# A change to a kernel

A Trainium2 kernel in Tile for eight cores. Each change is traced through the code before it is run; then its result is given, and at the end why.

## The inputs

From the reference program:

~~~python
D_MODEL = 1024
BATCH = 1
SEQ = 1024
DEPTH = 1
CHUNK = 64
Q_BLOCK = 128
SB_HEADS = 8
SB_HEAD_DIM = 64
SB_WIDTH = SB_HEADS * SB_HEAD_DIM
CA_HEADS = 8
CA_HEAD_DIM = 64
CA_WIDTH = CA_HEADS * CA_HEAD_DIM
CA_LEFT_CHUNKS = 8
CA_BAND = (CA_LEFT_CHUNKS + 1) * CHUNK
CA_PAD = CA_LEFT_CHUNKS * CHUNK
REL_CLIP = 128
N_REL = 2 * REL_CLIP + 1
IN_COLS = 3 * SB_WIDTH + 3 * CA_WIDTH + 2 * D_MODEL
PEER_HEADS = 8
PEER_N_KEYS = 128
PEER_N_EXPERTS = PEER_N_KEYS * PEER_N_KEYS
PEER_QUERY_DIM = 256
PEER_HALF = PEER_QUERY_DIM // 2
PEER_TOPK = 16
PEER_TOKEN_BLOCK = 128
RMS_EPS = 1e-6
NEG_INF = -1e30
kernel_name = "hybrid_stickbreak_chunkattn_peer"
_drawn_inputs = setup_float32
def setup_float32(seed: int = 0) -> dict:
    key = jax.random.key(0)
    ks = jax.random.split(key, 16)
    f32 = jnp.float32
    nrm = lambda k, shape, s: jax.random.normal(k, shape, f32) * s
    return {
        "x": nrm(ks[0], (BATCH, SEQ, D_MODEL), 1.0),
        "norm_mix": 1.0 + nrm(ks[1], (DEPTH, D_MODEL), 0.02),
        "w_in": nrm(ks[2], (DEPTH, D_MODEL, IN_COLS), D_MODEL ** -0.5),
        "w_sb_proj": nrm(ks[3], (DEPTH, SB_WIDTH, D_MODEL), SB_WIDTH ** -0.5),
        "w_ca_proj": nrm(ks[4], (DEPTH, CA_WIDTH, D_MODEL), CA_WIDTH ** -0.5),
        "ca_rel_bias": nrm(ks[5], (DEPTH, CA_HEADS, N_REL), 0.5),
        "w_out": nrm(ks[6], (DEPTH, D_MODEL, D_MODEL), D_MODEL ** -0.5),
        "norm_ffn": 1.0 + nrm(ks[7], (DEPTH, D_MODEL), 0.02),
        "peer_w_query": nrm(ks[8], (DEPTH, D_MODEL, PEER_HEADS * PEER_QUERY_DIM), D_MODEL ** -0.5),
        "peer_sub_keys": nrm(ks[9], (DEPTH, PEER_HEADS, 2, PEER_N_KEYS, PEER_HALF), PEER_HALF ** -0.5),
        "peer_u": nrm(ks[10], (DEPTH, PEER_N_EXPERTS, D_MODEL), D_MODEL ** -0.5),
        "peer_v": nrm(ks[11], (DEPTH, PEER_N_EXPERTS, D_MODEL), 0.5),
        "norm_final": 1.0 + nrm(ks[12], (D_MODEL,), 0.02),
    }
def setup_float32(seed=0):
    import zlib
    import numpy as np
    out = dict(_drawn_inputs(seed))
    spreads = {}
    factors = {}
    for name, (base, spread) in spreads.items():
        noise = np.random.default_rng([zlib.crc32(name.encode()), seed]).standard_normal(out[name].shape)
        drawn = base * np.exp(spread * noise) if base else spread * noise
        out[name] = __import__('jax').numpy.asarray(drawn.astype(out[name].dtype))
    for name, factor in factors.items():
        out[name] = (out[name] * factor).astype(out[name].dtype)
    return out
def setup_inputs():
    return {k: jnp.asarray(v).astype(jnp.bfloat16) for k, v in setup_float32(0).items()}
~~~

## The kernel

This version passes the check below.

~~~python
import concourse.bass as bass
from concourse import mybir
P = 128
BF = mybir.dt.bfloat16
F32 = mybir.dt.float32
I32 = mybir.dt.int32
ACT = mybir.ActivationFunctionType
OP = mybir.AluOpType
AX = mybir.AxisListType
GROUPS = [list(range(8))]
EPS = 1e-6
NEG = -1e30
RECTS = [(0, 1, 16), (1, 1, 8), (2, 2, 5), (4, 4, 3), (8, 8, 1)]
NCAND = sum(na * nb for _, na, nb in RECTS)
def input_shard_spec():
    ax = ("core_a", "core_b", "hbm")
    return {
        "peer_u": (None, ax, None),
        "peer_v": (None, ax, None),
        "ca_rel_bias": (None, ax, None),
    }
def kernel(tc, ins, outs):
    nc = tc.nc
    with tc.sbuf_pool(name="sb", bufs=1) as sb, tc.psum_pool(name="ps", bufs=1) as ps, tc.tile_pool(
        name="dr", bufs=1, space=bass.MemoryType.DRAM
    ) as dr:
        _body(tc, nc, sb, ps, dr, ins, outs)
class Arena:
    def __init__(self, pool):
        self.pool, self.top = pool, 0
    def take(self, nbytes):
        off = self.top
        self.top += (nbytes + 31) // 32 * 32
        return off
def _body(tc, nc, sb, ps, dr, ins, outs):
    V, S, T, G = nc.vector, nc.scalar, nc.tensor, nc.gpsimd
    arena = Arena(sb)
    def at(off, shape, dt, name):
        return sb.tile(shape, dt, name=name, offset=off)
    def new(shape, dt, name):
        n = 1
        for s in shape[1:]:
            n *= s
        return at(arena.take(n * mybir.dt.size(dt)), shape, dt, name)
    def bank(name, shape=None, dt=F32):
        return ps.tile(shape or [P, 512], dt, name=name, tag="bank", bufs=8)
    def sm(name, shape, dt):
        return bank(name, shape, dt)
    HF = [slice(0, 512), slice(512, 1024)]
    PE_, ACT_, DVE_ = mybir.EngineType.PE, mybir.EngineType.Activation, mybir.EngineType.DVE
    K = 1024
    A32 = arena.take(32 * K)
    B32 = arena.take(32 * K)
    C32 = arena.take(32 * K)
    D32 = arena.take(32 * K)
    E18 = arena.take(18 * K)
    F8 = arena.take(8 * K)
    H8 = arena.take(8 * K)
    R24 = arena.take(24 * K)
    epst = new([P, 2], F32, "epst")
    G.memset(epst[:], EPS)
    def sqrt_table():
        S.activation(out=epst[:, 1:2], in_=epst[:, 0:1], func=ACT.Sqrt)
    X4 = arena.take(4 * K)
    wz = at(X4 + 2 * K, [P, 512], BF, "wz")
    V.memset(wz[:], 0.0)
    def warm(n):
        pw = bank("warm")
        for _ in range(n):
            T.matmul(pw[:], lhsT=wz[:, 0:P], rhs=wz[:], start=True, stop=True)
    warm(6)
    sqrt_table()
    def const(name, base, pattern, cm, op, fill, init):
        t = new([P, P], BF, name)
        G.memset(t[:], init)
        G.affine_select(out=t[:], in_=t[:], pattern=pattern, compare_op=op, fill=fill, base=base, channel_multiplier=cm)
        return t
    ident = const("ident", 0, [[-1, P]], 1, OP.is_equal, 0.0, 1.0)
    flip = const("flip", -127, [[1, P]], 1, OP.is_equal, 0.0, 1.0)
    ntri = const("ntri", 0, [[-1, P]], 1, OP.is_ge, 0.0, -1.0)
    nones = new([P, P], BF, "nones")
    G.memset(nones[:], -1.0)
    iota_c = new([P, P, 4], BF, "iota_c")
    G.iota(iota_c[:], pattern=[[1, P], [0, 4]], base=0, channel_multiplier=0, allow_small_or_imprecise_dtypes=True)
    iota_n = new([P, P], I32, "iota_n")
    G.iota(iota_n[:], pattern=[[1, P]], base=0, channel_multiplier=0)
    iota_a = new([P, 16, 16], BF, "iota_a")
    G.iota(iota_a[:], pattern=[[1, 16], [0, 16]], base=0, channel_multiplier=0, allow_small_or_imprecise_dtypes=True)
    posc = new([P, NCAND], I32, "posc")
    off = 0
    for a0, na, nb in RECTS:
        G.iota(posc[:, off : off + na * nb], pattern=[[16, na], [1, nb]], base=a0 * 16, channel_multiplier=0)
        off += na * nb
    selz = new([P, 240], BF, "selz")
    G.memset(selz[:], 0.0)
    x = ins["x"]
    xs = at(A32, [P, 8, 1024], BF, "xs")
    xown = new([P, 1024], BF, "xown")
    w_in = ins["w_in"][0].rearrange("(k p) c -> p k c", p=P)
    wqkv = at(R24, [P, 8, 384], BF, "wqkv")
    wg = at(R24 + 6 * K, [P, 8, 256], BF, "wg")
    ed = dr.tile([1, 512], BF, name="ed")
    biasE = at(R24 + 16 * K, [P, 384], BF, "biasE")
    biasq = at(R24 + 16 * K + 1280, [P, 640], BF, "biasq")
    nc.gpsimd.dma_start(out=ed[:, 0:257], in_=ins["ca_rel_bias"][0])
    nc.gpsimd.dma_start(
        out=ed[:, 257:512].unsqueeze(2),
        in_=ins["ca_rel_bias"][0][:, 256:257].unsqueeze(1).to_broadcast([1, 255, 1]),
        allow_slow_non_contiguous=True,
    )
    for n in range(0, 4, 2):
        nc.scalar.dma_start(out=xs[:, n, :], in_=x[0, n * P : (n + 1) * P, :])
    for n in range(1, 4, 2):
        nc.sync.dma_start(out=xs[:, n, :], in_=x[0, n * P : (n + 1) * P, :])
    gain8 = new([8, P], BF, "gain8")
    gainf = new([8, P], BF, "gainf")
    nc.scalar.dma_start(out=gain8[:], in_=ins["norm_mix"][0].rearrange("(k p) -> k p", p=P))
    nc.gpsimd.dma_start(out=gainf[:], in_=ins["norm_ffn"][0].rearrange("(k p) -> k p", p=P))
    pid = nc.sync.partition_id()
    cols = [0, 1536, 512, 2048, 1024, 2560]
    for b, k0, k1 in [(0, 0, 4), (1, 0, 4), (0, 4, 8), (1, 4, 8)] + [(b, 0, 8) for b in range(2, 6)]:
        nc.sync.dma_start(
            out=wqkv[:, k0:k1, b * 64 : (b + 1) * 64], in_=w_in[:, k0:k1, bass.ds(pid * 64 + cols[b], 64)]
        )
    for n in range(4, 8):
        nc.sync.dma_start(out=xs[:, n, :], in_=x[0, n * P : (n + 1) * P, :])
    for b in range(2):
        nc.sync.dma_start(
            out=wg[:, :, b * 128 : b * 128 + 128], in_=w_in[:, :, bass.ds(pid * 128 + 3072 + b * 1024, 128)]
        )
    src = bass.AP(tensor=ed.tensor, offset=ed.offset + 1, ap=[[1, P], [1, 384]])
    nc.sync.dma_start(out=biasE[:], in_=src)
    nc.sync.dma_start(out=xown[:], in_=x[0, bass.ds(pid * P, P), :])
    un = []
    for i in range(16):
        m = i if i < 12 else 17 - i
        off = F8 + m * 2 * K if m < 4 else B32 + 16 * K + (m - 4) * 2 * K
        un.append(at(off, [P, 1024], BF, "un"))
    def un_load(i):
        nc.sync.dma_start(out=un[i][:], in_=ins["peer_u"][0, i * P : (i + 1) * P, :])
    for i in range(8):
        un_load(i)
    wproj = at(C32, [P, 8, 1024], BF, "wproj")
    nc.sync.dma_start(out=wproj[0:64], in_=ins["w_sb_proj"][0].rearrange("(s d) n -> d s n", d=64))
    nc.sync.dma_start(out=wproj[64:128], in_=ins["w_ca_proj"][0].rearrange("(s d) n -> d s n", d=64))
    wout = at(C32 + 16 * K, [P, 8, 1024], BF, "wout")
    nc.sync.dma_start(out=wout[:], in_=ins["w_out"][0].rearrange("(k p) c -> p k c", p=P))
    for i in range(8, 12):
        un_load(i)
    keys = at(B32 + 8 * K, [P, 16, P], BF, "keys")
    nc.sync.dma_start(out=keys[:], in_=ins["peer_sub_keys"][0].rearrange("h p n c -> n (h p) c"))
    gmixf = new([P, 8], F32, "gmixf")
    gffnf = new([P, 8], F32, "gffnf")
    ssq = new([P, 12], F32, "ssq")
    rstd = new([P, 12], F32, "rstd")
    def sumsq(on_act, src_, col, rows=slice(0, P)):
        n = src_.shape[-1]
        junk = at(H8 + (4 if on_act else 6) * K, [P, 1024], BF, "junk")
        if on_act:
            S.activation(out=junk[rows, 0:n], in_=src_, func=ACT.Square, accum_out=ssq[rows, col : col + 1])
        else:
            V.tensor_tensor_reduce(
                out=junk[rows, 0:n], in0=src_, in1=src_, scale=1.0, scalar=0.0, op0=OP.mult, op1=OP.add,
                accum_out=ssq[rows, col : col + 1],
            )
    def rs(col, rows=slice(0, P)):
        r = rstd[rows, col : col + 1]
        S.activation(out=r, in_=ssq[rows, col : col + 1], func=ACT.Sqrt, scale=1.0 / 1024, bias=epst[rows, 0:1])
        V.reciprocal(r, r)
        return r
    hT = at(A32 + 16 * K, [P, 8, 1024], BF, "hT")
    qz = at(R24 + 10 * K, [P, 1024], BF, "qz")
    qc = at(X4, [P, 1024], BF, "qc")
    V.memset(qz[64:128], 0.0)
    V.memset(qc[0:64], 0.0)
    kT = at(R24 + 12 * K, [P, 1024], BF, "kT")
    vv = at(R24 + 14 * K, [P, 8, P], BF, "vv")
    def cp(on_act, out, in_):
        if on_act:
            S.activation(out=out, in_=in_, func=ACT.Copy)
        else:
            V.tensor_copy(out, in_)
    def fold(lo, hi, on_act=(2, 5, 7)):
        for k in range(8):
            if k in on_act:
                S.activation(out=wqkv[:, k, lo:hi], in_=wqkv[:, k, lo:hi], func=ACT.Copy, scale=gmixf[:, k : k + 1])
            else:
                V.tensor_scalar(wqkv[:, k, lo:hi], wqkv[:, k, lo:hi], gmixf[:, k : k + 1], None, OP.mult)
    def foldg():
        for k in range(8):
            if k in (2, 5, 7):
                S.activation(out=wg[:, k, :], in_=wg[:, k, :], func=ACT.Copy, scale=gmixf[:, k : k + 1])
            else:
                V.tensor_scalar(wg[:, k, :], wg[:, k, :], gmixf[:, k : k + 1], None, OP.mult)
    def qk(hf, blk, mid=None):
        pq = bank("pq")
        for k in range(8):
            if k == 4 and mid:
                mid()
            T.matmul(pq[:], lhsT=wqkv[:, k, blk * P : (blk + 1) * P], rhs=hT[:, k, HF[hf]], start=k == 0, stop=k == 7)
        return pq
    SIG = arena.take(4 * K)
    rbs = at(X4 + 2 * K, [P, 1024], BF, "rbs")
    rhl = new([P, 8], BF, "rhl")
    def scales(hf):
        c = slice(hf * 4, hf * 4 + 4)
        S.activation(out=rstd[:, c], in_=ssq[:, c], func=ACT.Sqrt, scale=1.0 / 1024, bias=epst[:, 0:1])
        V.reciprocal(rstd[:, c], rstd[:, c])
        V.tensor_copy(rhl[:, c], rstd[:, c])
        dg = at(E18 + (13 + hf) * K, [P, 4, P], BF, "dg")
        G.tensor_tensor(
            dg[:], ident[:].unsqueeze(1).to_broadcast([P, 4, P]), rhl[:, c].unsqueeze(2).to_broadcast([P, 4, P]), OP.mult
        )
        return dg
    def spread(hf, dg):
        rb = bank("rb", [P, 4, P])
        T.matmul(rb[:], lhsT=nones[:], rhs=dg[:], start=True, stop=True)
        S.activation(out=rbs[:, HF[hf]], in_=rb[:].rearrange("p n t -> p (n t)"), func=ACT.Copy)
    def qk_out(hf, blk, pq):
        for dst, r in ((kT, slice(0, P)),) if blk else ((qz, slice(0, 64)), (qc, slice(64, P))):
            V.scalar_tensor_tensor(dst[r, HF[hf]], pq[r], (-0.125, -1.0)[blk], rbs[r, HF[hf]], OP.mult, OP.mult)
    def vmm(hf, pv=None, ns=range(4)):
        pv = pv or bank("pv", [P, 4, P])
        for n in ns:
            for k in range(8):
                T.matmul(
                    pv[:, n, :], lhsT=hT[:, k, (hf * 4 + n) * P : (hf * 4 + n + 1) * P], rhs=wqkv[:, k, 256:384], start=k == 0, stop=k == 7
                )
        return pv
    def v_out(hf, pv):
        for n in range(4):
            m = hf * 4 + n
            if True:
                S.activation(out=vv[:, m, :], in_=pv[:, n, :], func=ACT.Copy, scale=rstd[:, m : m + 1])
    def xt(n):
        tp = bank("tp", [P, 8, P], BF)
        for k in range(8):
            T.transpose(tp[:, k, :], xs[:, n, k * P : (k + 1) * P], ident[:])
        return tp
    def xt_out(n, on_act, tp):
        cp(on_act, hT[:, :, n * P : (n + 1) * P], tp[:])
    def ss(n, on_act):
        sumsq(on_act, xs[:, n, :], n)
    keysT = new([P, 16, P], BF, "keysT")
    def keys_mm(i):
        tp = sm("tpk", [P, 8, P], BF)
        for k in range(8):
            T.transpose(tp[:, k, :], keys[:, i * 8 + k, :], ident[:])
        return tp
    UT = [at(D32 + i * 16 * K, [P, 8, 1024], BF, "UT") for i in range(2)]
    def u_mm(i):
        tp = sm("tpu", [P, 8, P], BF)
        for k in range(8):
            T.transpose(tp[:, k, :], un[i][:, k * P : (k + 1) * P], ident[:])
        return tp
    def u_out(i, on_act, tp):
        cp(on_act, UT[i // 8][:, :, (i % 8) * P : (i % 8 + 1) * P], tp[:])
    def u_transpose(i, on_act):
        u_out(i, on_act, u_mm(i))
    sp = at(E18, [P, 36 * P], BF, "sp")
    wst = at(E18 + 9 * K, [P, 36 * P], BF, "wst")
    sps = at(D32 + 16 * K, [P, 28 * P], BF, "sps")
    offs = [sum((8 - j) * P for j in range(kb)) for kb in range(8)]
    offr = [o - 8 * P for o in offs]
    def zmm(z, kb, h, stop, r=slice(0, P)):
        w = min(512, 1024 - kb * P - h * 512)
        c = kb * P + h * 512
        T.matmul(z[:, 0:w], lhsT=kT[r, kb * P : (kb + 1) * P], rhs=qz[r, c : c + w], start=True, stop=stop, skip_group_check=True)
        return w
    def causal(t, o):
        G.affine_select(
            out=t[:, o : o + P], in_=t[:, o : o + P], pattern=[[1, P]], compare_op=OP.is_gt, fill=0.0, base=0, channel_multiplier=-1
        )
    def halves(kb):
        return range(2 if kb < 4 else 1)
    graw = at(B32, [P, 3, 256], F32, "graw")
    def bias_flip():
        pb = bank("pb", [P, 3, P])
        for b in range(3):
            T.matmul(pb[:, 2 - b, :], lhsT=biasE[:, b * P : (b + 1) * P], rhs=flip[:], start=True, stop=True)
        V.tensor_copy(biasq[:, 256:640], pb[:].rearrange("p b k -> p (b k)"))
        V.tensor_copy(biasq[:, 0:256].rearrange("p (b k) -> p b k", b=2), pb[:, 0:1, :].to_broadcast([P, 2, P]))
        V.memset(biasq[0:64, 576:640], NEG)
        V.memset(biasq[64:128, 0:64], NEG)
    def gate_mm(u):
        i, c = u % 2, u // 2 * 256
        pg = bank("pg")
        for k in range(8):
            T.matmul(pg[:, 0:256], lhsT=wg[:, k, i * P : (i + 1) * P], rhs=hT[:, k, c : c + 256], start=k == 0, stop=k == 7)
        return pg
    def gate_scale(u, out, pg):
        V.tensor_tensor(out, pg[:, 0:256], rbs[:, u // 2 * 256 : u // 2 * 256 + 256], OP.mult)
    def gate_tanh(u, in_):
        q = u // 2 * 2
        S.activation(out=gs_[:, q : q + 2, u % 2, :], in_=in_.rearrange("p (s t) -> p s t", s=2), func=ACT.Tanh, scale=-0.5)
    gs_ = at(B32 + 12 * K, [P, 8, 2, P], BF, "gsend")
    sig = at(SIG, [P, 8, 2, P], BF, "sig")
    def gate_send():
        with tc.collective(replica_groups=GROUPS, shared_outs=[sig[:]], sems=1) as cc:
            (rcv,) = cc.sems
            inc = cc.remote_dma_broadcast_einops(
                sig[:].rearrange("p r g t -> p r (g t)"), gs_[:].rearrange("p s g t -> p s (g t)"), remote_sem=rcv, rearrange="R p S t -> S p R t"
            )
            cc.wait_inc(rcv, inc, acquire=[sig[:]])
    stat = new([P, 5, 8], F32, "stat")
    O = at(R24 + 20 * K, [P, 1024], BF, "O")
    d0 = D32 + 23 * K
    soff = [d0, d0 + 2560, B32 + 4 * K, R24, d0 + 5120, d0 + 7168, B32 + 4 * K + 2560, d0 + 8704]
    sf = [at(soff[j], [P, (min(7 - j, 4) + 1) * P], F32, "sf") for j in range(8)]
    pr = [at(H8 + (j % 3) * 1280, [P, 640], BF, "pr") for j in range(8)]
    prT = [at(H8 + 3840 + (j % 3) * 1280, [P, 5, P], BF, "prT") for j in range(8)]
    s4 = None
    def nblk(j):
        return min(7 - j, 4) + 1
    def ca_far():
        nonlocal s4
        s4 = bank("s4", [P, 4, P])
        for i in range(4):
            m = 7 - i
            T.matmul(s4[:, i, :], lhsT=qc[64:128, m * P : (m + 1) * P], rhs=kT[64:128, m * P : (m + 1) * P], start=True, stop=True)
    def ca_scores(j):
        n = 7 - j
        nb = nblk(j)
        w = min(nb, 4) * P
        c = (n - nb + 1) * P
        s = bank("s")
        T.matmul(s[:, 0:w], lhsT=qc[64:128, n * P : (n + 1) * P], rhs=kT[64:128, c : c + w], start=True, stop=True)
        return s
    def ca_max(j, s):
        n = 7 - j
        nb = nblk(j)
        w = min(nb, 4) * P
        b0 = 640 - nb * P
        m, nm, sm_, rc, m5 = (stat[:, i, n : n + 1] for i in range(5))
        init = -3e38
        if nb == 5:
            V.tensor_tensor_reduce(
                out=sf[j][:, 512:640], in0=s4[:, j, :], in1=biasq[:, 512:640], scale=1.0, scalar=init, op0=OP.add, op1=OP.max, accum_out=m5
            )
            init = m5
        V.tensor_tensor_reduce(
            out=sf[j][:, 0:w], in0=s[:, 0:w], in1=biasq[:, b0 : b0 + w], scale=1.0, scalar=init, op0=OP.add, op1=OP.max, accum_out=m
        )
        V.tensor_scalar(nm, m, -1.0, None, OP.mult)
    def ca_exp(j):
        n = 7 - j
        S.activation(
            out=pr[j][:, 0 : nblk(j) * P], in_=sf[j][:, 0 : nblk(j) * P], func=ACT.Exp, bias=stat[:, 1, n : n + 1], accum_out=stat[:, 2, n : n + 1]
        )
    def ca_scale(j):
        n = 7 - j
        w = nblk(j) * P
        V.reciprocal(stat[:, 3, n : n + 1], stat[:, 2, n : n + 1])
        V.tensor_scalar(pr[j][:, 0:w], pr[j][:, 0:w], stat[:, 3, n : n + 1], None, OP.mult)
    def ca_transposes(j):
        pt = bank("pt", [P, 5, P], BF)
        for b in range(nblk(j)):
            T.transpose(pt[:, b, :], pr[j][:, b * P : (b + 1) * P], ident[:])
        return pt
    def ca_out(j):
        n = 7 - j
        nb = nblk(j)
        for b in range(nb):
            T.matmul(
                po[n // 4][64:128, n % 4 * P : (n % 4 + 1) * P],
                lhsT=vv[:, n - nb + 1 + b, 64:128],
                rhs=prT[j][:, b, :],
                start=b == 0,
                stop=b == nb - 1,
                skip_group_check=True,
            )
    def sb_logw(kb):
        o = offs[kb]
        zs = []
        for h in halves(kb):
            z = bank("zb")
            w = zmm(z, kb, h, False)
            lo = o + h * 512
            T.matmul(z[:, 0:w], lhsT=ntri[:], rhs=sp[:, lo : lo + w], start=False, stop=kb == 7, skip_group_check=True)
            if kb < 7:
                s0 = P if h == 0 else 0
                ro = offr[kb + 1] - P + h * 512
                T.matmul(z[:, s0:w], lhsT=nones[:], rhs=sps[:, ro + s0 : ro + w], start=False, stop=True, skip_group_check=True)
            zs.append((z, lo, w))
        return zs
    def sb_exp(zs):
        for z, lo, w in zs:
            S.activation(out=wst[:, lo : lo + w], in_=z[:, 0:w], func=ACT.Exp)
            if lo in offs:
                causal(wst, lo)
    def sb_out(kb, bs=(0, 1)):
        o = offs[kb]
        for b in bs:
            if b < kb // 4:
                continue
            lo, hi = max(kb * P, b * 512), b * 512 + 512
            T.matmul(
                po[b][0:64, lo - b * 512 : 512],
                lhsT=vv[:, kb, 0:64],
                rhs=wst[:, o + lo - kb * P : o + hi - kb * P],
                start=kb == (6 if b else 3),
                stop=kb == (7 if b else 0),
                skip_group_check=True,
            )
    def sp_sums(kb):
        if kb:
            o, ro, w = offs[kb], offr[kb], 1024 - kb * P
            G.tensor_copy(sps[:, ro : ro + P], sp[:, o : o + P])
            if kb < 7:
                G.tensor_tensor(sps[:, ro + P : ro + w], sp[:, o + P : o + w], sps[:, offr[kb + 1] : offr[kb + 1] + w - P], OP.add)
    def pair(j):
        kb = 7 - j
        zs, sc = [], {}
        for h in halves(kb):
            z = bank("z")
            zs.append((z, zmm(z, kb, h, True, slice(0, 64))))
            if h == 0:
                if j == 0:
                    ca_far()
                else:
                    sc[j - 1] = ca_scores(j - 1)
            elif j == 7:
                sc[7] = ca_scores(7)
        return zs, sc
    def sp_act(kb, zs):
        for h, (z, n) in enumerate(zs):
            lo = offs[kb] + h * 512
            S.activation(out=sp[:, lo : lo + n], in_=z[:, 0:n], func=ACT.Softplus)
            if h == 0:
                causal(sp, lo)
    with tc.manual_schedule(engines={PE_, ACT_, DVE_}):
        t = {n: xt(n) for n in (1, 0)}
        t[3] = xt(3)
        tpw = bank("tpw", [P, 8], BF)
        T.transpose(tpw[:], gain8[:], ident[0:8, 0:8])
        t[2] = xt(2)
        ss(1, True)
        xt_out(1, False, t[1])
        ss(0, True)
        xt_out(0, False, t[0])
        V.tensor_copy(gmixf[:], tpw[:])
        xt_out(3, True, t[3])
        V.tensor_copy(hT[:, 0:4, 2 * P : 3 * P], t[2][:, 0:4, :])
        S.activation(out=hT[:, 4:8, 2 * P : 3 * P], in_=t[2][:, 4:8, :], func=ACT.Copy)
        fold(0, 128, (6, 7))
        q0 = qk(0, 0)
        fold(128, 256, (4, 6, 7))
        ss(2, True)
        k0 = qk(0, 1)
        ss(3, False)
        fold(256, 384)
        dg0 = scales(0)
        t = [xt(4), xt(5)]
        v0 = vmm(0, None, (0, 1))
        t += [xt(6), xt(7)]
        vmm(0, v0, (2, 3))
        ss(4, True)
        xt_out(4, False, t[0])
        xt_out(5, False, t[1])
        ss(6, False)
        ss(5, True)
        xt_out(6, True, t[2])
        xt_out(7, False, t[3])
        ss(7, True)
        dg1 = scales(1)
        spread(0, dg0)
        q1 = qk(1, 0)
        qk_out(0, 0, q0)
        qk_out(0, 1, k0)
        S.activation(out=epst[:, 1:2], in_=epst[:, 0:1], func=ACT.Softplus)
        tpf = bank("tpw", [P, 8], BF)
        T.transpose(tpf[:], gainf[:], ident[0:8, 0:8])
        V.tensor_copy(gffnf[:], tpf[:])
        k1 = qk(1, 1, lambda: spread(1, dg1))
        foldg()
        v_out(0, v0)
        qk_out(1, 0, q1)
        qk_out(1, 1, k1)
        bias_flip()
        v1 = vmm(1)
        late_gate = None
        def gate_raw():
            nonlocal late_gate
            if late_gate:
                g, pg = late_gate
                gate_scale(g, graw[:, g, :], pg)
                late_gate = None
        ahead = [pair(0), pair(1)]
        for j in range(8):
            kb = 7 - j
            zs, sc_ = ahead.pop(0)
            sp_act(kb, zs)
            if j < 7:
                gate_raw()
            if j == 1:
                v_out(1, v1)
            if j == 4:
                u_out(0, True, tu)
            sp_sums(kb)
            if 1 <= j < 7:
                ahead.append(pair(j + 1))
            g = {1: 0, 2: 1, 4: 2}.get(j)
            if g is not None:
                pg = gate_mm(g)
            elif j == 3:
                tu = u_mm(0)
            for i in sc_:
                ca_max(i, sc_[i])
            if g is not None:
                late_gate = (g, pg)
        po = [bank("po") for _ in range(2)]
        ca_exp(0)
        gate_raw()
        ca_scale(0)
        order = [6, 5, 4, 3, 2, 1, 0, 7]
        pgs = {}
        for j, kb in enumerate(order):
            if j < 7:
                ca_exp(j + 1)
            zs = sb_logw(kb)
            if j in (2, 3):
                gate_scale(j + 4, pgs[j + 4][:, 0:256], pgs[j + 4])
            if j == 0:
                pgs = {i: gate_mm(i) for i in (3, 4, 5)}
                for u in pgs:
                    gate_scale(u, pgs[u][:, 0:256], pgs[u])
            if j in (1, 2):
                pgs[j + 5] = gate_mm(j + 5)
            if j == 0:
                tu = u_mm(1)
            pt = ca_transposes(j)
            sb_exp(zs)
            V.tensor_copy(prT[j][:, 0 : nblk(j), :], pt[:, 0 : nblk(j), :])
            if j < 7:
                ca_scale(j + 1)
            if j == 0:
                u_out(1, False, tu)
            if j == 3:
                for u in range(3):
                    gate_tanh(u, graw[:, u, :])
            if j < 5:
                gate_tanh(j + 3, pgs.pop(j + 3)[:, 0:256])
            if j == 4:
                gate_send()
            if j:
                ca_out(j - 1)
                sb_out(order[j - 1])
        ca_out(7)
        V.tensor_copy(O[:, 0:512], po[0][:])
        sb_out(7)
        S.activation(out=O[:, 512:1024], in_=po[1][:], func=ACT.Copy)
        sqrt_table()
    wq = [at(A32 + i * 16 * K, [P, 8, 1024], BF, "wq") for i in range(2)]
    wqd = ins["peer_w_query"][0].rearrange("(k p) c -> p k c", p=P)
    nc.sync.dma_start(out=wq[0][:], in_=wqd[:, :, 0:1024])
    Or = at(R24 + 22 * K, [P, 8, P], BF, "Or")
    with tc.collective(replica_groups=GROUPS, shared_outs=[Or[:]], sems=1) as cc:
        (rcv,) = cc.sems
        inc = cc.remote_dma_broadcast_einops(
            Or[:], O[:].rearrange("p (s t) -> p s t", s=8), remote_sem=rcv, rearrange="R p S t -> S p R t"
        )
        cc.wait_inc(rcv, inc, acquire=[Or[:]])
    for i in range(2, 7):
        u_transpose(i, i % 2 == 1)
    mg = [at(R24 + (4 + 4 * i) * K, [P, 8, P], F32, "mg") for i in range(2)]
    mT = at(R24 + 12 * K, [P, 8, P], BF, "mT")
    py = [bank("py") for _ in range(2)]
    x2 = at(X4, [P, 1024], F32, "x2")
    hx = at(R24 + 18 * K, [P, 1024], BF, "hx2")
    h2o = at(R24 + 22 * K, [P, 8, P], BF, "h2o")
    msq = new([P, 1], F32, "msq")
    def first_half(rows=slice(0, P)):
        V.tensor_scalar(msq[rows], ssq[rows, 8:9], 1.0 / 1024, EPS, OP.mult, OP.add)
    def total_rs(rows=slice(0, P), col=9):
        r = rstd[rows, 10:11]
        S.activation(out=r, in_=ssq[rows, col : col + 1], func=ACT.Sqrt, scale=1.0 / 1024, bias=msq[rows])
        V.reciprocal(r, r)
        return r
    for i in range(12, 16):
        un_load(i)
    with tc.manual_schedule(engines={PE_, ACT_, DVE_}):
        br = []
        for hf in range(2):
            br.append([bank("brs"), bank("brc")])
            for r in range(4):
                c = (hf * 4 + r) * P
                for s in range(8):
                    for i in range(2):
                        T.matmul(
                            br[hf][i][:, r * P : (r + 1) * P],
                            lhsT=wproj[i * 64 : (i + 1) * 64, s, c : c + P],
                            rhs=Or[i * 64 : (i + 1) * 64, s, :],
                            start=s == 0,
                            stop=s == 7,
                        )
        def merge(hf):
            for i in range(2):
                V.scalar_tensor_tensor(
                    mg[i][:, hf * 4 : hf * 4 + 4, :], sig[:, hf * 4 : hf * 4 + 4, i, :], 1.0,
                    br[hf][i][:].rearrange("p (r t) -> p r t", t=P), OP.add, OP.mult,
                )
            sl = slice(hf * 4, hf * 4 + 4)
            V.tensor_tensor(mT[:, sl, :], mg[0][:, sl, :], mg[1][:, sl, :], OP.add)
        def project(h, k0):
            for k in range(k0, k0 + 4):
                T.matmul(py[h][:], lhsT=mT[:, k, :], rhs=wout[:, k, HF[h]], start=k == 0, stop=k == 7)
        merge(0)
        u_transpose(7, True)
        nc.scalar.dma_start(out=wq[1][:], in_=wqd[:, :, 1024:2048])
        tu = u_mm(12)
        project(0, 0)
        merge(1)
        project(1, 0)
        u_out(12, True, tu)
        project(0, 4)
        project(1, 4)
        for hf in range(2):
            V.scalar_tensor_tensor(x2[:, HF[hf]], py[hf][:], 0.5, xown[:, HF[hf]], OP.mult, OP.add)
            sumsq(True, x2[:, HF[hf]], 8 + hf)
        first_half()
        u_transpose(8, False)
        r = total_rs()
        V.tensor_scalar(hx[:, HF[0]], x2[:, HF[0]], r, None, OP.mult)
        S.activation(out=hx[:, HF[1]], in_=x2[:, HF[1]], func=ACT.Copy, scale=r)
        um = [u_mm(9), u_mm(10)]
        km = [keys_mm(i) for i in range(2)]
        tp2 = []
        for k0, k1 in ((0, 4), (4, 6), (6, 8)):
            tp = bank("tp2", [P, k1 - k0, P], BF)
            for k in range(k0, k1):
                T.transpose(tp[:, k - k0, :], hx[:, k * P : (k + 1) * P], ident[:])
            if k1 < 8:
                V.tensor_tensor(h2o[:, k0:k1, :], tp[:], gffnf[:, k0:k1].unsqueeze(2).to_broadcast([P, k1 - k0, P]), OP.mult)
            else:
                for k in range(k0, k1):
                    S.activation(out=h2o[:, k, :], in_=tp[:, k - k0, :], func=ACT.Copy, scale=gffnf[:, k : k + 1])
        um.append(u_mm(11))
        for i in range(2):
            V.tensor_copy(keysT[:, i * 8 : i * 8 + 8, :], km[i][:])
        for i in range(3):
            u_out(9 + i, i != 1, um[i])
    x27 = at(SIG, [16, 1024], F32, "x27")
    nc.sync.dma_start(out=x27[:], in_=x2[112:128])
    h2 = at(E18, [P, 8, 1024], BF, "h2")
    with tc.collective(replica_groups=GROUPS, shared_outs=[h2[:]], sems=1) as cc:
        (rcv,) = cc.sems
        inc = cc.remote_dma_broadcast_einops(
            h2[:], h2o[:].rearrange("p k t -> p (k t)"), remote_sem=rcv, repeat="R p f -> S p R f"
        )
        cc.wait_inc(rcv, inc, acquire=[h2[:]])
    h2v = h2[:].rearrange("p r (k t) -> p r k t", k=8)
    sc = at(R24 + 8 * K, [P, 16, P], F32, "sc")
    def q_part(i):
        pq = bank("pqq", [P, 4, P])
        for h in range(4):
            for k in range(8):
                c = (i % 2 * 4 + h) * P
                T.matmul(pq[:, h, :], lhsT=wq[i // 2][:, k, c : c + P], rhs=h2o[:, k, :], start=k == 0, stop=k == 7)
        qh = at(R24 + i * K, [P, 4, P], BF, "qh")
        ql = at(R24 + 4 * K + i * K, [P, 4, P], BF, "ql")
        S.activation(out=qh[:], in_=pq[:], func=ACT.Copy)
        V.tensor_tensor(ql[:], pq[:], qh[:], OP.subtract)
        return qh, ql
    def score_part(i, q):
        psc = bank("psc", [P, 4, P])
        for h in range(4):
            for x_ in range(2):
                T.matmul(psc[:, h, :], lhsT=q[x_][:, h, :], rhs=keysT[:, i * 4 + h, :], start=x_ == 0, stop=x_ == 1)
        V.scalar_tensor_tensor(
            sc[:, i * 4 : i * 4 + 4, :].bitcast(I32),
            psc[:].bitcast(I32),
            -128,
            iota_n[:].unsqueeze(1).to_broadcast([P, 4, P]),
            OP.bitwise_and,
            OP.bitwise_or,
        )
    q_ = None
    for i in range(5):
        nq = q_part(i) if i < 4 else None
        if 1 <= i < 4:
            u_transpose(12 + i, True)
        if q_ is not None:
            score_part(i - 1, q_)
        q_ = nq
    av = at(B32, [P, 16, 1024], BF, "av")
    def u_block(i, hfs=(0, 1)):
        for hf in hfs:
            pu = bank("pu")
            for k in range(8):
                T.matmul(
                    pu[:],
                    lhsT=UT[i // 8][:, k, (i % 8) * P : (i % 8 + 1) * P],
                    rhs=h2v[:, hf * 4 : hf * 4 + 4, k, :],
                    start=k == 0,
                    stop=k == 7,
                )
            S.activation(out=av[:, i, HF[hf]], in_=pu[:], func=ACT.Gelu)
    top = new([P, 16, 16], F32, "top")
    for hp in range(16):
        tmp = at(R24 + (hp % 2) * 512, [P, P], F32, "tmpk")
        V.max(top[:, hp, 0:8], sc[:, hp, :])
        V.match_replace(tmp[:], top[:, hp, 0:8], sc[:, hp, :], NEG)
        V.max(top[:, hp, 8:16], tmp[:])
    tidx = at(R24 + 16 * K, [P, 16, 16], I32, "tidx")
    tid2 = at(R24 + 20 * K, [P, 256, 2], BF, "tid2")
    V.tensor_scalar(tidx[:], top[:].bitcast(I32), 127, None, OP.bitwise_and)
    V.tensor_copy(tid2[:], tidx[:].rearrange("p h a -> p (h a)").unsqueeze(2).to_broadcast([P, 256, 2]))
    topv = top[:].rearrange("p (h s) a -> p h s a", s=2)
    cand = at(R24 + 1 * K, [P, 8, NCAND], F32, "cand")
    off = 0
    for a0, na, nb in RECTS:
        V.tensor_tensor(
            cand[:, :, off : off + na * nb].rearrange("p h (a b) -> p h a b", a=na),
            topv[:, :, 0, a0 : a0 + na].unsqueeze(3).to_broadcast([P, 8, na, nb]),
            topv[:, :, 1, 0:nb].unsqueeze(2).to_broadcast([P, 8, na, nb]),
            OP.add,
        )
        off += na * nb
    V.scalar_tensor_tensor(
        cand[:].bitcast(I32), cand[:].bitcast(I32), -256, posc[:].unsqueeze(1).to_broadcast([P, 8, NCAND]), OP.bitwise_and, OP.bitwise_or
    )
    best = new([P, 8, 16], F32, "best")
    for h in range(8):
        tmp = at(R24 + 3 * K + (h % 2) * 256, [P, NCAND], F32, "tmpc")
        V.max(best[:, h, 0:8], cand[:, h, :])
        V.match_replace(tmp[:], best[:, h, 0:8], cand[:, h, :], NEG)
        V.max(best[:, h, 8:16], tmp[:])
    abi = at(R24 + 5 * K, [P, 8, 2, 16], I32, "abi")
    abb = at(R24 + 6 * K, [P, 16, 16], BF, "abb")
    V.tensor_scalar(abi[:, :, 0, :], best[:].bitcast(I32), 240, 4, OP.bitwise_and, OP.logical_shift_right)
    V.tensor_scalar(abi[:, :, 1, :], best[:].bitcast(I32), 15, None, OP.bitwise_and)
    V.tensor_copy(abb[:], abi[:].rearrange("p h s k -> p (h s) k"))
    eq = at(R24 + 7 * K, [P, 16, 16, 16], BF, "eq")
    V.tensor_tensor(
        eq[:], abb[:].unsqueeze(2).to_broadcast([P, 16, 16, 16]), iota_a[:].unsqueeze(1).to_broadcast([P, 16, 16, 16]), OP.is_equal
    )
    eq2 = eq[:].rearrange("p h a (m z) -> p (h a) m z", z=2)
    V.tensor_tensor(eq2, eq2, tid2[:].unsqueeze(2).to_broadcast([P, 256, 8, 2]), OP.mult)
    for w in (8, 4, 2, 1):
        V.tensor_tensor(eq[:, :, 0:w, :], eq[:, :, 0:w, :], eq[:, :, w : 2 * w, :], OP.add)
    ge = at(R24 + 4 * K, [P, 8, 16], F32, "ge")
    gs = at(R24 + 4 * K + 512, [P, 8], F32, "gs")
    ijg = at(R24 + 15 * K, [P, 3, 8, 16], BF, "ijg")
    V.tensor_copy(ijg[:, 0:2].rearrange("p s h k -> p h s k"), eq[:, :, 0, :].rearrange("p (h s) k -> p h s k", s=2))
    V.tensor_tensor(ge[:], best[:], best[:, :, 0:1].to_broadcast([P, 8, 16]), OP.subtract)
    T3 = new([P, 3, P], BF, "T3")
    def router_end():
        S.activation(out=ge[:], in_=ge[:], func=ACT.Exp)
        V.tensor_reduce(out=gs[:], in_=ge[:], axis=AX.X, op=OP.add)
        V.reciprocal(gs[:], gs[:])
        V.tensor_tensor(ijg[:, 2], ge[:], gs[:].unsqueeze(2).to_broadcast([P, 8, 16]), OP.mult)
        tp = sm("tpg", [P, 3, P], BF)
        for i in range(3):
            T.transpose(tp[:, i, :], ijg[:, i].rearrange("p h k -> p (h k)"), ident[:])
        V.tensor_copy(T3[:], tp[:])
    Wr = [at(C32 + c * 8 * K, [P, 8, 16, 32], BF, "Wr") for c in range(4)]
    Ws = [at(F8 if c % 2 == 0 else R24 + 8 * K, [P, 8, 16, 32], BF, "Ws") for c in range(4)]
    ic = iota_c[:].unsqueeze(1).to_broadcast([P, 4, P, 4])
    def w_onehots(q):
        base = H8 if q % 2 == 0 else R24 + 16 * K
        EJ = at(base, [P, 4, P, 4], BF, "EJ")
        EI = at(base + 4 * K, [P, 4, P, 4], BF, "EI")
        def tok(i):
            return T3[:, i, q * 16 : q * 16 + 16].rearrange("p (g t) -> p g t", g=4).unsqueeze(2).to_broadcast([P, 4, P, 4])
        V.tensor_tensor(EJ[:], tok(1), ic, OP.is_equal)
        V.tensor_tensor(EI[:], tok(0), ic, OP.is_equal)
        V.tensor_tensor(EI[:], EI[:], tok(2), OP.mult)
        return EJ, EI
    def w_build(q, E):
        EJ, EI = E
        c, s = q // 2, q % 2
        for g in range(4):
            pw = sm("pw", [P, 4, P], F32)
            for t in range(4):
                T.matmul(pw[:, t, :], lhsT=EJ[:, g, :, t], rhs=EI[:, g, :, t], start=True, stop=True)
            tt = s * 16 + g * 4
            S.activation(out=Ws[c][:, :, :, tt : tt + 4].rearrange("p s i t -> p t (s i)"), in_=pw[:], func=ACT.Copy)
        if s == 1:
            with tc.collective(replica_groups=GROUPS, shared_outs=[Wr[c][:]], sems=1) as cc:
                (rcv,) = cc.sems
                inc = cc.remote_dma_broadcast_einops(
                    Wr[c][:].rearrange("p r i t -> p r (i t)"),
                    Ws[c][:].rearrange("p s i t -> p s (i t)"),
                    remote_sem=rcv,
                    rearrange="R p S f -> S p R f",
                )
                cc.wait_inc(rcv, inc, acquire=[Wr[c][:]])
    Vt = at(A32, [P, 16, 1024], BF, "Vt")
    vd = ins["peer_v"][0].rearrange("(i p) d -> p i d", p=P)
    for i in range(4):
        nc.sync.dma_start(out=Vt[:, i * 4 : i * 4 + 4, :], in_=vd[:, i * 4 : i * 4 + 4, :])
    for i in range(5):
        u_block(i)
    u_block(5, (0,))
    router_end()
    E = w_onehots(0)
    u_block(5, (1,))
    for i in range(6, 16):
        u_block(i)
        if 6 <= i < 14:
            w_build(i - 6, E)
            if i < 13:
                E = w_onehots(i - 5)
    gfin = at(R24 + 24 * K - 2 * K, [P, 1024], BF, "gfin")
    nc.sync.dma_start(out=gfin[:], in_=ins["norm_final"][:].partition_broadcast(P))
    fin = at(R24 + 10 * K, [P, 1024], BF, "fin")
    xg = at(R24 + 12 * K, [P, 1024], F32, "xg")
    fin7 = at(R24 + 16 * K, [16, 1024], BF, "fin7")
    xg7 = at(R24 + 18 * K, [16, 1024], F32, "xg7")
    fall = at(E18, [P, 8, 1024], BF, "fall")
    part = at(D32 + 16 * K, [P, 8, 1024], BF, "part")
    fl = [at(C32 + hf * 8 * K, [16, 8, 512], BF, "fl") for hf in range(2)]
    ov = outs[0][0].rearrange("(r p) d -> p r d", p=P)
    HQ = [slice(0, 512), slice(512, 896), slice(896, 1024)]
    A, Pre, acc = {}, {}, {}
    def pieces(q):
        return HQ if q == 7 else HF
    def weigh(q):
        c, s = q // 2, q % 2
        A[q] = at(D32 + (q % 4) * 4 * K, [P, 16, 8, 16], BF, "A")
        for lo, hi in ((0, 8), (8, 14), (14, 16)) if q == 0 else ((0, 16),):
            V.tensor_tensor(
                A[q][:, lo:hi].rearrange("p i r t -> p r i t"),
                Wr[c][:, :, lo:hi, s * 16 : s * 16 + 16],
                av[:, lo:hi].rearrange("p i (r t) -> p r i t", r=8)[:, :, :, q * 16 : q * 16 + 16],
                OP.mult,
            )
    def partial(q, h, mid=None):
        sl = pieces(q)[h]
        w = sl.stop - sl.start
        pp = bank("pp", [P, w])
        for i in range(16):
            if i == 8 and mid:
                mid()
            T.matmul(pp[:], lhsT=A[q][:, i].rearrange("p r t -> p (r t)"), rhs=Vt[:, i, sl], start=i == 0, stop=i == 15)
        Pse = at(R24 + q % 2 * 2 * K + sl.start * 2, [P, w], BF, "Pse")
        S.activation(out=Pse[:], in_=pp[:], func=ACT.Copy)
        return Pse
    def spread_out(cc, k, dst, src, **kw):
        inc = cc.remote_dma_broadcast_einops(dst, src, remote_sem=cc.sems[k], **kw)
        cc.wait_inc(cc.sems[k], inc, acquire=[dst])
    def pre_tile(q, h):
        sl = pieces(q)[h]
        Pre[q, h] = at(H8 + (q - 6) * 2 * K + sl.start * 2, [P, sl.stop - sl.start], BF, "Pre")
        return Pre[q, h]
    def send_pre(cc, k, q, h, Pse):
        spread_out(cc, k, Pre[q, h][:], Pse[:], rearrange="R (S t) d -> S (R t) d", sizes={"t": 16})
    def reduce_piece(q, h):
        sl = pieces(q)[h]
        row = q % 7 * 16
        acc[q, h] = bank("acc", [P, sl.stop - sl.start])
        T.matmul(acc[q, h][:], lhsT=selz[:, 112 - row : 240 - row], rhs=Pre[q, h][:], start=True, stop=True)
    def add_parts(rows, hf):
        sl = HF[hf]
        V.tensor_reduce(out=xg[rows, sl], in_=part[rows, :, sl].rearrange("p r d -> p d r"), axis=AX.X, op=OP.add)
        V.tensor_tensor(x2[rows, sl], x2[rows, sl], xg[rows, sl], OP.add)
    def squares(rows, g=None):
        for hf in range(2):
            sl = HF[hf]
            if g:
                V.tensor_tensor(x2[rows, sl], x2[rows, sl], acc[g, hf][rows], OP.add)
            sumsq(True, x2[rows, sl], 8 + hf, rows)
            V.tensor_tensor(xg[rows, sl], x2[rows, sl], gfin[rows, sl], OP.mult)
            if hf == 0:
                first_half(rows)
    def scale(rows):
        r = total_rs(rows)
        V.tensor_scalar(fin[rows], xg[rows], r, None, OP.mult)
    def residual7(h):
        sl = HQ[h]
        V.tensor_tensor(x27[:, sl], x27[:, sl], acc[7, h][0:16], OP.add)
        sumsq(True, x27[:, sl], 8 + h, slice(0, 16))
    def gain7(h):
        V.tensor_tensor(xg7[:, HQ[h]], x27[:, HQ[h]], gfin[0:16, HQ[h]], OP.mult)
    def mean7():
        V.scalar_tensor_tensor(msq[0:16], ssq[0:16, 9:10], 1.0 / 1024, msq[0:16], OP.mult, OP.add)
    def scale7():
        r = total_rs(slice(0, 16), 10)
        V.scalar_tensor_tensor(fin7[:, 0:512], x27[:, 0:512], r, gfin[0:16, 0:512], OP.mult, OP.mult)
        S.activation(out=fin7[:, 512:1024], in_=xg7[:, 512:1024], func=ACT.Copy, scale=r)
    def gather(cc, k, rows):
        spread_out(cc, k, fall[rows], fin[rows], repeat="R p f -> S p R f")
        nc.sync.dma_start(out=ov[rows], in_=fall[rows])
    G1, G2, G3 = slice(0, 64), slice(64, 96), slice(96, 112)
    S.activation(out=epst[:, 1:2], in_=av[:, 15, 1023:1024], func=ACT.Sqrt, scale=0.0, bias=epst[:, 0:1])
    with tc.manual_schedule(engines={PE_, ACT_, DVE_}):
        weigh(0)
        weigh(1)
        with nc.allow_low_precision(reason="0/1 values"):
            V.tensor_reduce(out=selz[:, 112:128], in_=ident[:].rearrange("p (r m) -> p m r", r=8), axis=AX.X, op=OP.add)
        for q in range(6):
            for hf in range(2):
                Pse = partial(q, hf)
                dst = part[q * 16 : q * 16 + 16, :, HF[hf]]
                with tc.collective(replica_groups=GROUPS, shared_outs=[dst], sems=1) as cc:
                    spread_out(cc, 0, dst, Pse[:], rearrange="R (S t) d -> S t R d", sizes={"t": 16})
                if hf == 0:
                    weigh(q + 2)
                if (q, hf) == (3, 0):
                    add_parts(G1, 0)
                if (q, hf) == (4, 0):
                    add_parts(G1, 1)
                    squares(G1)
                    scale(G1)
                if (q, hf) == (5, 0):
                    with tc.collective(replica_groups=GROUPS, shared_outs=[fall[G1]], sems=1) as cc:
                        gather(cc, 0, G1)
                if q == 5:
                    add_parts(G2, hf)
        late = [pre_tile(q, h)[:] for q in (6, 7) for h in range(len(pieces(q)))]
        with tc.collective(replica_groups=GROUPS, shared_outs=late + [fall[G2], fall[G3], fl[0][:], fl[1][:]], sems=9) as cc:
            Pse = partial(6, 0)
            send_pre(cc, 0, 6, 0, Pse)
            Pse = partial(6, 1)
            send_pre(cc, 1, 6, 1, Pse)
            squares(G2)
            scale(G2)
            gather(cc, 2, G2)
            Pse = partial(7, 0)
            send_pre(cc, 3, 7, 0, Pse)
            for h in range(2):
                reduce_piece(6, h)
            squares(G3, 6)
            Pse = partial(7, 1, lambda: scale(G3))
            send_pre(cc, 4, 7, 1, Pse)
            Pse = partial(7, 2, lambda: reduce_piece(7, 0))
            send_pre(cc, 5, 7, 2, Pse)
            residual7(0)
            gather(cc, 6, G3)
            reduce_piece(7, 1)
            residual7(1)
            first_half(slice(0, 16))
            reduce_piece(7, 2)
            residual7(2)
            gain7(1)
            mean7()
            gain7(2)
            scale7()
            incs = [
                cc.remote_dma_broadcast_einops(fl[hf][:], fin7[:, HF[hf]], remote_sem=cc.sems[7 + hf], repeat="R p f -> S p R f")
                for hf in range(2)
            ]
            for hf in range(2):
                cc.wait_inc(cc.sems[7 + hf], incs[hf], acquire=[fl[hf][:]])
    nc.sync.dma_start(out=ov[112:128, :, HF[0]], in_=fl[0][:])
    nc.scalar.dma_start(out=ov[112:128, :, HF[1]], in_=fl[1][:])
~~~

## The check

Each version is built for the chip and then run in the instruction-level simulator with its race detector on. The run must end, and the outputs must be finite and agree with the reference within bounds. A version can fail by a data race, a semaphore race, a deadlock, NaN or inf, wrong values, a read of memory that it has not written, or a refusal by the build. The simulator fills memory that was never written with NaN and refuses most reads of bytes that still belong to an earlier tile. Tile gives a tile its slot at its first write; tiles of one tag take their slots in the order in which the code first writes them, while other ready work may be reordered; a deadlock over slots is found when the kernel is built.

## Change 1, to the kernel above

~~~diff
--- before.py
+++ after.py
@@ -76,7 +76,6 @@
         G.affine_select(out=t[:], in_=t[:], pattern=pattern, compare_op=op, fill=fill, base=base, channel_multiplier=cm)
         return t
     ident = const("ident", 0, [[-1, P]], 1, OP.is_equal, 0.0, 1.0)
-    flip = const("flip", -127, [[1, P]], 1, OP.is_equal, 0.0, 1.0)
     ntri = const("ntri", 0, [[-1, P]], 1, OP.is_ge, 0.0, -1.0)
     nones = new([P, P], BF, "nones")
     G.memset(nones[:], -1.0)
@@ -99,13 +98,15 @@
     w_in = ins["w_in"][0].rearrange("(k p) c -> p k c", p=P)
     wqkv = at(R24, [P, 8, 384], BF, "wqkv")
     wg = at(R24 + 6 * K, [P, 8, 256], BF, "wg")
-    ed = dr.tile([1, 512], BF, name="ed")
-    biasE = at(R24 + 16 * K, [P, 384], BF, "biasE")
+    ed = dr.tile([1, 768], BF, name="ed")
     biasq = at(R24 + 16 * K + 1280, [P, 640], BF, "biasq")
-    nc.gpsimd.dma_start(out=ed[:, 0:257], in_=ins["ca_rel_bias"][0])
+    table = ins["ca_rel_bias"][0]
     nc.gpsimd.dma_start(
-        out=ed[:, 257:512].unsqueeze(2),
-        in_=ins["ca_rel_bias"][0][:, 256:257].unsqueeze(1).to_broadcast([1, 255, 1]),
+        out=ed[:, 511:768].unsqueeze(2), in_=table[:, ::-1].unsqueeze(2), allow_slow_non_contiguous=True
+    )
+    nc.gpsimd.dma_start(
+        out=ed[:, 0:511].unsqueeze(2),
+        in_=table[:, 256:257].unsqueeze(1).to_broadcast([1, 511, 1]),
         allow_slow_non_contiguous=True,
     )
     for n in range(0, 4, 2):
@@ -128,8 +129,8 @@
         nc.sync.dma_start(
             out=wg[:, :, b * 128 : b * 128 + 128], in_=w_in[:, :, bass.ds(pid * 128 + 3072 + b * 1024, 128)]
         )
-    src = bass.AP(tensor=ed.tensor, offset=ed.offset + 1, ap=[[1, P], [1, 384]])
-    nc.sync.dma_start(out=biasE[:], in_=src)
+    src = bass.AP(tensor=ed.tensor, offset=ed.offset + 127, ap=[[-1, P], [1, 640]])
+    nc.sync.dma_start(out=biasq[:], in_=src)
     nc.sync.dma_start(out=xown[:], in_=x[0, bass.ds(pid * P, P), :])
     un = []
     for i in range(16):
@@ -274,12 +275,7 @@
     def halves(kb):
         return range(2 if kb < 4 else 1)
     graw = at(B32, [P, 3, 256], F32, "graw")
-    def bias_flip():
-        pb = bank("pb", [P, 3, P])
-        for b in range(3):
-            T.matmul(pb[:, 2 - b, :], lhsT=biasE[:, b * P : (b + 1) * P], rhs=flip[:], start=True, stop=True)
-        V.tensor_copy(biasq[:, 256:640], pb[:].rearrange("p b k -> p (b k)"))
-        V.tensor_copy(biasq[:, 0:256].rearrange("p (b k) -> p b k", b=2), pb[:, 0:1, :].to_broadcast([P, 2, P]))
+    def bias_mask():
         V.memset(biasq[0:64, 576:640], NEG)
         V.memset(biasq[64:128, 0:64], NEG)
     def gate_mm(u):
@@ -476,7 +472,7 @@
         v_out(0, v0)
         qk_out(1, 0, q1)
         qk_out(1, 1, k1)
-        bias_flip()
+        bias_mask()
         v1 = vmm(1)
         late_gate = None
         def gate_raw():
~~~

### Trace

1. The diff in order.
   - Hunk 1 removes `flip`, a [P,P] bf16 constant of 256 bytes in the arena.
   - Hunk 2 widens DRAM tile `ed` from 512 to 768 elements and drops `biasE`. Two gpsimd DMAs now write `ed[:, 511:768]` from `table[:, ::-1]` and `ed[:, 0:511]` from broadcast entry 256.
   - Hunk 3 changes the sync load: source offset 127, steps `[[-1, P], [1, 640]]`, destination all of `biasq`.
   - Hunk 4 turns `bias_flip` into `bias_mask`. One `bank` tile `pb`, three matmuls and two VectorE copies go, while two memsets stay.
   - Hunk 5 renames the call.

2. Hunk 1. Does anything still read `flip` or `biasE`? In the old code `flip` is read only as `rhs=flip[:]` in `bias_flip`, and `biasE` only there and in its load; all of these are removed. Arena allocations after `ident` move down 256 bytes, a multiple of 32. The fixed regions A32 to R24 and X4 are taken earlier and stay put. `SIG` is taken later but only through its variable. Space shrinks.

3. Old values, as the target. `biasE[p, c] = ed[1 + p + c]`. `flip[p, k]` is 1 where p + k = 127. The matmul gives `pb[m, 2-b, k] = biasE[127-k, 128b+m]`, which is old `ed[128 + 128b + m - k]`. Column c = 256 + 128(2-b) + k makes 128b - k = 512 - c, so `biasq[m, c]` is old `ed[640 + m - c]` for c from 256 to 639. Old `ed[i]` is table[min(i, 256)]. Columns 0 to 255 copy block 0, old `ed[384 + m - k]`. Its smallest index is 257, so all of them are table[256].

4. New values. Slice 511:768 has 257 elements and the reversed table has 257. Thus `ed[511 + t] = table[256 - t]`, and `ed[0..510] = table[256]`. The load gives `biasq[p, c] = ed[127 - p + c]`.
   - Row 0, column 639: index 766, t = 255, table[1]. Old: 640 + 0 - 639 = 1. Equal.
   - Row 127, column 639: index 639, t = 128, table[128]. Old: 128. Equal.
   - Row 64, column 512: index 575, t = 64, table[192]. Old: 640 + 64 - 512 = 192. Equal.
   - Row 0, column 384: index 511, table[256]. Old: 256. Equal.
   - Row 127, column 0: index 0, table[256]. Old far block: table[256]. Equal.
   In general the index is 640 + p - c where that is at most 256, and the clipped entry otherwise. The old route moved bf16 values through a one-hot fp32 product and back to bf16, so the values are the same.

5. Could the load read out of bounds or unwritten DRAM? The smallest index is 127 - 127 + 0 = 0 and the largest is 127 + 639 = 766. The tile holds 0 to 767, and the two writes cover 0..510 and 511..767 with no gap and no overlap. Every byte read is written.

6. Is the load ordered behind both writes? It is built on `ed.tensor`, so Tile sees an access to the same DRAM tile. If an extent were taken naively from steps, it would run from offset 127 to 127 - 127 + 639 = 639, which still meets both written ranges. A correct extent, 0 to 766, meets both as well. The writes are on gpsimd and the read is on sync; the Trainium skill's DMA page says only a completion semaphore orders them, and Tile generates that wait from the dependency.

7. Are the negative steps legal? The source is DRAM, so its step of -1 names no SBUF partition. The destination `biasq[:]` walks dim 0 by one row and 640 contiguous elements, within the SBUF partition rule. Repeated source elements are allowed: the Trainium skill's DMA page says a source may repeat, while a destination may not, and no destination repeats here. The reversed write is [1, 257, 1] on both sides after `unsqueeze(2)`, with single-element runs and the slow-pattern flag. It makes 257 descriptors, small against the limits. Whether the slicing accepts `::-1` is not shown by the printed lines; no rule quoted forbids it. This remains a residual risk.

8. `biasq` memory. It spans R24 + 16K + 1280 to R24 + 16K + 2560. Neighbours alive then are `vv`, ending at 16K, and `O`, starting at 20K. `hx` at 18K and `tidx` at 16K come later. No earlier tile owns these bytes, and the DMA now writes all 640 columns on 128 partitions, so nothing is left as NaN.

9. Masks. `V.memset(biasq[0:64, 576:640], NEG)` and its twin overwrite DMA bytes. Could the DMA land after a memset? The DMA precedes in program order on the same tile, so the write-after-write dependency gives VectorE a wait. `ca_max` reads `biasq` later on VectorE, after both. For a read spanning DMA bytes and memset bytes, Tile tracks each producer. The masked columns match the old ones.

10. Does that wait close a cycle? The sync load waits on gpsimd DMAs that depend on an input; sync's earlier loads write fresh tiles. Nothing before it needs VectorE's later work, so VectorE's stall ends. The old matmul waited for `biasE` at the same point in the queue.

11. PSUM slots. Removing `pb` drops one `bank` allocation between `rb` and `v1`. A tile after the gap now has one tile fewer ahead of it for the 8 slots. Among `v1`, `z`, `s4`, `s` and the `pg` tiles, distances are unchanged. The live set before j = 0 is `v1`, `z`, `s4`, `z`, `s`: five of eight. `sp_act` and `v_out` release without needing anything from `bias_flip`. No deadlock arises, and no PSUM reader was left behind.

12. Waits removed with the block: the PE wait for `biasE` and VectorE's wait on `pb`. Did another instruction rely on them? Tile records dependencies per consumer, so `v1` keeps its own on `hT` and `wqkv`, and Tile generates any wait still needed from them.

13. Weighing. The value map agrees at both corners, the middle and the clip edge, and bounds and coverage are exact. The riskiest new access is the load with `ap=[[-1, P], [1, 640]]`; it closes on offset 127, which makes the lowest index 0, and on the two writes that fill 0 to 767. What remains is possible refusal of a reversed slice or negative step by the builder, which no line establishes. The forecast is a pass.

Verdict before the run: it passes the check (chance of passing: 80 in 100).

### Result

The version was refused by the build.

~~~text
ValueError: I-142: neuron-cc cannot compile the DMA traced at kernel.py:133. Its source access pattern on ca_rel_bias is [[-1, 257], [1, 1]] ([step, count] in elements, after Bass reshaped it to match the other side), starting at element 256. Dim 0 has a step of -1, and only a later dim may step backwards through DRAM. Issue one DMA for each step of dim 0, or copy in forward order and reorder afterwards (a matmul with a flipped identity reverses the partitions of finite values).
~~~

## Trying a fix

The message names a DMA whose source on `ca_rel_bias` is [[-1, 257], [1, 1]] from element 256. That is `table[:, ::-1].unsqueeze(2)`: the size-1 axis vanished, leaving the 257 backward steps in dim 0, where neuron-cc allows none. The hunk that reverses the table set this off. The new load repeats the slip: `ap=[[-1, P], [1, 640]]` also walks DRAM backwards in dim 0. A repair must give both DMAs a forward dim 0 and keep `biasq[p, c]` equal to table[min(640 + p - c, 256)] before masking. With `ed` filled forwards, offset 640 and `[[1, P], [-1, 640]]` yield index 640 + p - c, putting the reversal in a later dim. Issuing 128 row loads would also serve, but this keeps one load and no matmul.

~~~diff
--- before.py
+++ after.py
@@ -103,8 +103,8 @@
     table = ins["ca_rel_bias"][0]
     nc.gpsimd.dma_start(
-        out=ed[:, 511:768].unsqueeze(2), in_=table[:, ::-1].unsqueeze(2), allow_slow_non_contiguous=True
+        out=ed[:, 0:257], in_=table
     )
     nc.gpsimd.dma_start(
-        out=ed[:, 0:511].unsqueeze(2),
+        out=ed[:, 257:768].unsqueeze(2),
         in_=table[:, 256:257].unsqueeze(1).to_broadcast([1, 511, 1]),
         allow_slow_non_contiguous=True,
@@ -130,6 +130,6 @@
             out=wg[:, :, b * 128 : b * 128 + 128], in_=w_in[:, :, bass.ds(pid * 128 + 3072 + b * 1024, 128)]
         )
-    src = bass.AP(tensor=ed.tensor, offset=ed.offset + 127, ap=[[-1, P], [1, 640]])
-    nc.sync.dma_start(out=biasq[:], in_=src)
+    src = bass.AP(tensor=ed.tensor, offset=ed.offset + 640, ap=[[1, P], [-1, 640]])
+    nc.sync.dma_start(out=biasq[:], in_=src, allow_slow_non_contiguous=True)
     nc.sync.dma_start(out=xown[:], in_=x[0, bass.ds(pid * P, P), :])
     un = []
~~~

Both dim 0 steps are now forward. The load reads indices 1 to 767; writes of 257 and 511 elements fill 0 to 767, and no space is added. The reversed last dim makes 81,920 single-element runs, 5,120 per engine over 16 engines, below 65,535. The risks are another builder limit on such runs or a dependency range mishandled for a negative step. The message permits backward later dims, so a pass is the likelier result. Chance of passing: 77 in 100.

The patched version passed the check.

The run confirms that the build accepts the forward copy and the `[[1, P], [-1, 640]]` load and that the outputs agree with the reference; the patched version was not run on a chip. The patch cures the fault for the check and adds no order. It gives up the reversed copy in `ed` and the contiguous 640-element rows, while `flip`, `biasE` and the matmuls stay removed. No run tested either hunk alone, and the `biasq` load as first written never met the build's verdict. The try's remark that 128 row loads would also serve is not borne out. Over the forward `ed`, each row load would have one real dim, stepped backwards, which is the form refused in the message. Over the reversed `ed`, the refused copy would remain.

## Why change 1 failed

The deciding rule comes from the message: a DRAM pattern may step backwards only in a dim after dim 0. Before the change these lines were protected because their DMAs walked DRAM forwards, in `ed[:, 0:257]` and in `[[1, P], [1, 384]]`, and `rhs=flip[:]` did the reversal on TensorE. That the changed `biasq` load would have been refused too is likely, since its dim 0 also steps by -1; the message names only the copy from `ca_rel_bias`.

On a chip. The build refuses this version, so no program exists and nothing reaches a chip.

The trace in hindsight. Step 7 failed. It asked whether the negative steps are legal and closed with "Whether the slicing accepts `::-1` is not shown by the printed lines; no rule quoted forbids it." The step did call this a residual risk, but the absence of a quoted rule was allowed to stand for permission, and step 13 left it behind a pass at 80. Step 13 also named the load with `ap=[[-1, P], [1, 640]]` as the riskiest new access and closed it on bounds and coverage, which say nothing about the direction of a step. Step 7 had cleared that source because it "names no SBUF partition", which answers a different rule.

The printed code did show both patterns: a reversed outermost real dim in `table[:, ::-1].unsqueeze(2)`, and an open -1 in dim 0 of the load. The rule itself is known from the message. What was visible is that both are new operand forms, and that the kernel before the change reverses with `flip`, never with a DMA.

The index arithmetic in steps 3 to 5 holds, but a refused kernel never reaches it. The patched version gives `biasq` the same values with index 640 + p - c over a forward `ed`. The form of step 3 was thus already the one to load with: the partition steps forwards and the column backwards.

To carry over. When a change moves a reversal into a DMA, write out the DRAM side's [step, count] list after leading size-1 dims drop and check dim 0: a step of -1 there is refused by the build, while a backward step is allowed only in a later dim.
